# A change to a kernel

A Trainium2 kernel in raw Bass. Each change is traced through the code before it is run; then its result is given, and at the end why.

## The inputs

From the reference program:

~~~python
D_MODEL = 1024
BATCH = 1
SEQ = 512
DEPTH = 2
DEC_BATCH = 8
DEC_SEQ = 8
PAST_LEN = 256
PAGE_SIZE = 128
D_MIX = D_MODEL
D_CONV = D_MIX // 4
N_HEADS = 8
HEAD_DIM = 64
N_KV = 2
GROUP = N_HEADS // N_KV
D_ATT = N_HEADS * HEAD_DIM
D_POOL = D_MIX - D_CONV - D_ATT
N_POOL = 4
POOL_GD = D_POOL // N_POOL
POOL_WINDOWS = (2, 4, 8, 16)
POOL_MAX = 16
CONV_W = 31
L_BLK = 64
TOP_N = 16
WINDOW = 512
Q_BLOCK = 128
DEC_Q_BLOCK = 1
FORCE = 1e4
NEG = -1e30
TINY = 1e-30
ATT_SCALE = HEAD_DIM ** -0.5
D_FF = 2816
N_EXPERTS = 8
TOP_K = 2
D_FF_E = 1408
ALPHA = (2 * DEPTH) ** 0.25
BETA = (8 * DEPTH) ** -0.25
LN_EPS = 1e-5
OFF_GLU = 2 * D_CONV
OFF_Q = OFF_GLU + D_ATT
OFF_KC = OFF_Q + 2 * N_KV * HEAD_DIM
OFF_KS = OFF_KC + 2 * N_KV * HEAD_DIM
OFF_KW = OFF_KS + 2 * N_KV * HEAD_DIM
OFF_GATE = OFF_KW + 3 * N_HEADS
D_IN = OFF_GATE + D_POOL
IN_SPLITS = (OFF_GLU, OFF_Q, OFF_KC, OFF_KS, OFF_KW, OFF_GATE)
kernel_name = 'hymba_conv_nsa_pool_deepnorm_step'
~~~

The reference program's inputs, by name, type and shape:

~~~text
x_prompt: float32 [1, 512, 1024]
x_sample: float32 [8, 8, 1024]
cache_cmp_kv: float32 [2, 20, 128, 2, 2, 64]
cache_slc_kv: float32 [2, 20, 128, 2, 2, 64]
cache_swa_kv: float32 [2, 8, 256, 2, 2, 64]
state_conv: float32 [2, 8, 30, 256]
state_pool: float32 [2, 8, 15, 256]
page_table: int32 [8, 2]
ln_in_g: float32 [1024]
ln_in_b: float32 [1024]
w_in: float32 [2, 1024, 2072]
b_in: float32 [2, 2072]
conv_dw_w: float32 [2, 31, 256]
conv_dw_b: float32 [2, 256]
conv_ln_g: float32 [2, 256]
conv_ln_b: float32 [2, 256]
conv_pw_w: float32 [2, 256, 256]
conv_pw_b: float32 [2, 256]
cmp_pe: float32 [2, 2, 64, 64]
cmp_w: float32 [2, 2, 4096, 64]
pool_w: float32 [2, 4, 64, 64]
pool_scale: float32 [2, 256]
w_out: float32 [2, 1024, 1024]
b_out: float32 [2, 1024]
ln1_g: float32 [2, 1024]
ln1_b: float32 [2, 1024]
ln2_g: float32 [2, 1024]
ln2_b: float32 [2, 1024]
ffn_w_gu: float32 [1, 1024, 5632]
ffn_w_dn: float32 [1, 2816, 1024]
moe_w_router: float32 [1, 1024, 8]
moe_b_router: float32 [1, 8]
moe_w_gu: float32 [1, 8, 1024, 2816]
moe_w_dn: float32 [1, 8, 1408, 1024]
~~~

## The kernel

This version passes the check below. Parts that the changes do not touch are left out, as marked.

~~~python
import concourse.bass as bass
import numpy as np
from concourse import mybir
from contextlib import ExitStack
F32 = mybir.dt.float32
F32R = mybir.dt.float32r
I32 = mybir.dt.int32
ALU = mybir.AluOpType
ACT = mybir.ActivationFunctionType
AX = mybir.AxisListType
P = 128
D = 1024
KD = D // P
SEQ, NB, TB = 512, 8, 8
# ... lines 15 to 29 left out
DFF, DFE, NE = 2816, 1408, 8
NFC = DFF // 256
NEC = 6
CH = 128
ROWS = 2 * TOK
NT = NE + ROWS // CH
# ... lines 36 to 50 left out
PAR, NPAR = columns([("bin", 17), ("cw", 2 * CW), ("cb", 2), ("clg", 2), ("clb", 2), ("pwb", 2), ("psc", 2),
                     ("bo", KD), ("g1", KD), ("b1", KD), ("g2", KD), ("b2", KD)])
CON, NCON = columns([("ident", P), ("invw", 2), ("invt", 2 * PW), ("hmask", NH),
                     ("cbias", 4 * NKV * GRP * NBP), ("spast", PAST), ("snew", NPAIR * NS), ("scmp", NPAIR * NBLK)])
MCON, NMCON = columns([("ustrict", P), ("ones", P), ("rev", NE), ("iota", NE), ("task", NE * NT), ("iota1", P), ("rb", NE)])
def schedule():
    out = [("lm", "lnc"), ("lv", "act")]
    for l in range(DEPTH):
        out += [(f"{n}.{l}", "dve" if n[0] == "a" else "act") for key in ("glu", "kcks", "kwp") for n in TILES[key]]
        out += [(f"gate.{l}", "act"), (f"cmp0.{l}", "dve"), (f"q0.{l}", "act"), (f"q1.{l}", "act"), (f"q2.{l}", "act")]
        out += [(f"cm.{l}", "lnc"), (f"q3.{l}", "act")]
        out += [(f"vt{t}.{l}", "act") for t in range(5)] + [(f"cvar.{l}", "act")]
        out += [(f"cmp1.{l}", "dve"), (f"pm0.{l}", "act"), (f"pm1.{l}", "act"), (f"vct.{l}", "act"), (f"gs.{l}", "dve")]
        out += [(f"pw{c}.{l}", "act") for c in range(2)]
        out += [(f"o{m}.{l}", "dve") for m in range(KD)]
        out += [(f"lm1.{l}", "lnc"), (f"lv1.{l}", "act")]
        if l == 0:
            for c in range(NFC + 1):
                if c < NFC:
                    out += [(f"fg0.{c}", "act"), (f"fu0.{c}", "dve"), (f"fg1.{c}", "act"), (f"fu1.{c}", "dve")]
                if c > 0:
                    out += [(f"fd{m}.{c - 1}", "dve") for m in range(KD)]
            out += [("lm2", "lnc"), ("lv2", "act")]
        else:
            out += [("rl", "act"), ("rt", "dve"), ("ht0", "act"), ("ht1", "act"), ("rk", "dve")] + [(f"ht{t}", "act") for t in range(2, 5)]
    return out
def in_order(eng, own):
    counts = {}
    def done(ins, event=own, start=0):
        ins.then_inc(event, 1)
        counts[id(event)] = counts[id(event)] + 1 if id(event) in counts else 1
        eng.wait_ge(event, start + counts[id(event)])
    return done
def program(nc, a):
    sched = schedule()
    ZI = {name: n for n, (name, _) in enumerate(sched)}
    ctx = ExitStack()
    with ctx:
        def sb(name, width, rows=P, dt=F32):
            return ctx.enter_context(nc.sbuf_tensor(name, [rows, width], dt))
        def in_place_of_next(name, width):
            with nc.sbuf_tensor(name, [P, width], F32R) as t:
                return t
        DHI = in_place_of_next("down_high", 4096)
        INHI = in_place_of_next("in_high", KD * TOK)
        H = sb("h", KD * TOK)
        MHI = in_place_of_next("mixed_high", KD * TOK)
        X = sb("x", KD * TOK)
        HHI = in_place_of_next("h_high", KD * TOK)
        YT = sb("yt", KD * TOK)
        INLO = in_place_of_next("in_low", KD * TOK)
        WHI = in_place_of_next("w_high", 4096)
        WR = [sb("w0", 4096)]
        WMID = in_place_of_next("w_middle", 4096)
        WR.append(sb("w1", 4096))
        WLO = in_place_of_next("w_low", 4096)
        WR.append(sb("w2", 4096))
        HLO = in_place_of_next("h_low", KD * TOK)
        QA = sb("qarena", 5 * D)
        KVZ = sb("kvz", 4 * TOK)
        GHI = in_place_of_next("hidden_high", 4096)
        CA = sb("carena", 4096)
        VG = sb("vtok", 5 * 280)
        UE = sb("uext", 2 * (UP + NB * US))
        GLO = in_place_of_next("hidden_low", KD * TOK)
        PA = sb("parena", 5632)
        DLB = in_place_of_next("down_low", 4096)
        BIAS = sb("bias", NH * SEQ)
        PAR_ = sb("par", DEPTH * NPAR + 2 * KD)
        CON_ = sb("con", NCON)
        MEAN = sb("mean", P)
        MEANC = sb("meanc", P)
        CCT = sb("cct", 2 * NBLK)
        VC = sb("vc", P, rows=NBLK)
        PC = sb("pc", 2 * NBLK)
        CBD = sb("cblocks", NKV * NBP)
        SM = sb("sm", 96)
# ... lines 128 to 134 stand in the diff
        h = H[:, :].rearrange("p (k n) -> p k n", k=KD)
        x = X[:, :].rearrange("p (k n) -> p k n", k=KD)
        yt = YT[:, :].rearrange("p (k n) -> p k n", k=KD)
        conv = X[:, 0:2 * TOK].rearrange("p (c n) -> p c n", c=2)
        sig = X[:, 2 * TOK:4 * TOK].rearrange("p (c n) -> p c n", c=2)
        pooled = sig
        ext = X[:, 4 * TOK:4 * TOK + 2 * EXT].rearrange("p (c n) -> p c n", c=2)
        gT = X[0:24, 4 * TOK + 2 * EXT:5 * TOK + 2 * EXT]
        wgate = X[:, 5 * TOK + 2 * EXT:5 * TOK + 2 * EXT + 192].rearrange("p (k n) -> p k n", k=KD)
        gx = YT[0:24, 4 * EXT + 96:4 * EXT + 96 + NPAIR * P]
        win_a = YT[:, 0:2 * EXT].rearrange("p (c n) -> p c n", c=2)
        win_b = YT[:, 2 * EXT:4 * EXT].rearrange("p (c n) -> p c n", c=2)
        qp = QA[:, 0:GRP * SEQ].rearrange("p (j n) -> p j n", j=GRP)
        qs = QA[:, NKV * GRP * SEQ:].rearrange("p (a b r) -> p a b r", a=NPAIR, b=2)
        kvz = KVZ[:, :].rearrange("p (k n) -> p k n", k=4)
        kc_rows = CA[:, 0:2 * TOK].rearrange("p (c n) -> p c n", c=2)
        cpair = CA[:, :].rearrange("p (s w b g n) -> p s w b g n", s=2, w=2, b=2, g=NPG)
        vg = VG[:, :].rearrange("p (t n) -> p t n", t=5)
        ue = UE[:, :].rearrange("p (c n) -> p c n", c=2)
        cmpt = PA[:, 0:2 * (NBLK + 1) * LB].rearrange("p (c b g l) -> p c b g l", c=2, g=NKV, l=LB // 2)
        pr = [ap.rearrange("p (j n) -> p j n", j=GRP)
              for ap in (PA[:, 0:2048], PA[:, 2048:4096], X[:, 4 * TOK:4 * TOK + 2048], X[:, 0:2048])]
        pcmp = [PC[:, NBLK * i:NBLK * (i + 1)] for i in range(2)]
        ptr = PA[:, 4096:5632].rearrange("p (s n) -> p s n", s=3)
        MIXED = (0, 1, 6, 7, 2, 3, 4, 5)
        tiles = lambda t: t[:, :].rearrange("p (k n) -> p k n", k=KD)
        h_parts = tiles(HHI), tiles(HLO)
        in_parts = tiles(INHI), tiles(INLO)
        in_at = [(WR[1], WMID, 512 + D * i) for i in range(3)] + [(WR[2], WLO, 3 * D)]
        in_raw = [raw[:, at:at + D] for raw, _, at in in_at]
        in_w_low = [low[:, at:at + D] for _, low, at in in_at]
        in_w_high = [WLO[:, D * i:D * (i + 1)] for i in range(3)]
        gate_parts = [WMID[:, 3584 + 192 * i:3584 + 192 * (i + 1)].rearrange("p (k n) -> p k n", k=KD) for i in range(2)]
        cmpw = QA[:, 2048:4096].rearrange("p (l e) -> p l e", e=HD)
        mixed_parts = tiles(MHI), tiles(GLO)
        hid_parts = tuple(t[:, 0:4 * TOK].rearrange("p (s k n) -> p s k n", s=2, k=2) for t in (GHI, GLO))
        hid = PA[:, 5 * TOK:6 * TOK]
        piece_raw = [WR[1][:, D * i:D * (i + 1)] for i in range(4)]
        piece_parts = [(WHI[:, D * i:D * (i + 1)], WLO[:, D * i:D * (i + 1)]) for i in range(4)]
        silu = PA[:, 4 * TOK:5 * TOK]
        sq = PA[:, 5 * TOK:7 * TOK].rearrange("p (s n) -> p s n", s=2)
        hsum = PA[:, 8 * TOK:9 * TOK]
        std = PA[:, 7 * TOK:8 * TOK]
        poolw = CA[:, 2048:2048 + 2 * P].rearrange("p (c n) -> p c n", c=2)
        pww = CA[:, 2048 + 2 * P:2048 + 6 * P].rearrange("p (c n) -> p c n", c=2)
        cstd = CA[:, 2048 + 6 * P:2048 + 6 * P + TOK]
        csq = yt[:, 6:8, :]
        bias = BIAS[:, :].rearrange("p (h n) -> p h n", h=NH)
        cct = CCT[:, :].rearrange("p (c n) -> p c n", c=2)
        ident = CON_[:, 0:P]
        cbias = CON_[:, CON["cbias"]:CON["cbias"] + 256].rearrange("p (i k n) -> p i k n", i=4, n=NBP)
        htok = QA[:, :].rearrange("p (t n) -> p t n", t=5)
        xg = PA[:, 0:D]
        first_rows = PA[:, 0:5 * P].rearrange("p (t n) -> p t n", t=5)
        x_parts = [GLO[:, D * (1 + i):D * (2 + i)].rearrange("p (k n) -> p k n", k=KD) for i in range(2)]
        up_high = MHI, HHI
        up_low = WHI, WMID, WLO
        DN_FREE = [3 - NEC, 4 - NEC, 2 - NEC, 0, 1, 5 - NEC]
        DOWN = [(0, 0), (1, 0), (2, 0), (0, 1), (1, 1), (3, 0)]
        dn_raw = [t[:, 2048 * i:2048 * (i + 1)] for t in (CA, BIAS) for i in range(2)]
        dn_low = [t[:, 2048 * i:2048 * (i + 1)] for t in (GHI, DLB) for i in range(2)]
        dn_high = [DHI[:, 2048 * i:2048 * (i + 1)] for i in range(2)]
        dn_wide = lambda c: 2 * D if c < NEC - 1 else D
        eh_parts = [t.rearrange("p (s k n) -> p s k n", s=2, k=2) for t in (GLO[:, 3 * D:3 * D + 512], MHI[:, 4096:4608])]
        esil = PA[:, 3584:4096].rearrange("p (s n) -> p s n", s=2)
        ehid = PA[:, 4096:4608].rearrange("p (s n) -> p s n", s=2)
        ysb = PA[:, 4608:5632]
        MC = KVZ[:, 0:NMCON]
        RT = KVZ[:, 640:1664]
        wrt = KVZ[:, 1664:1728].rearrange("p (k n) -> p k n", k=KD)
        ygat = [t[:, 2048 * i:2048 * (i + 1)].rearrange("p (w n) -> p w n", w=2) for t in (X, YT) for i in range(2)]
        xf = H[:, 0:2048].rearrange("p (s n) -> p s n", s=2)
        lnrow = UE[:, 0:D], VG[:, 0:D]
        stat = lambda n: lambda t, r: SM[0:r, 4 * (t % 2) + n:4 * (t % 2) + n + 1]
        ysum, center_by, square_sum, rstd = (stat(n) for n in range(4))
        squares_out = H[:, 2048:3072]
        zrow = BIAS[:, 0:D]
        logits = BIAS[0:NE, D:D + TOK]
# ... lines 213 to 217 left out
        def pair(name, rows=P):
# ... lines 219 to 226 left out
        def pieces(name, rows=slice(0, P)):
# ... lines 228 to 230 left out
        def ev(name):
            return ctx.enter_context(nc.semaphore(name))
# ... lines 233 to 235 left out
        w_loaded = [ctx.enter_context(nc.semaphore(f"w_loaded{i}")) for i in range(3)]
        d_loaded = [ctx.enter_context(nc.semaphore(f"d_loaded{i}")) for i in range(4)]
# ... lines 238 to 264 left out
        x_turned, xT_ready, e_full, e_silu, e_hid, eT_full, eT_ready, e_down, e_yout = (
            ctx.enter_context(nc.semaphore(n)) for n in ("x_turned", "xT_ready", "e_full", "e_silu", "e_hid", "eT_full",
# ... lines 267 to 323 left out
        def _(sp):
# ... lines 325 to 328 left out
            sp.dma_start(PT[:, :], a["page_table"]).then_inc(pt_in, 16)
            def load_in(l, i):
                n = l * IN_ALL + i
                if i >= 4:
                    sp.wait_ge(z_full, ZI[in_read[n - 4]] + 1)
                elif l == 1 and i == 0:
                    sp.wait_ge(z_full, ZI[f"fd{KD - 1}.{NFC - 1}"] + 1)
                sp.dma_start(in_raw[n % 4], a["w_in"][l, i]).then_inc(in_loaded[n % 4], 16)
            for i in range(4):
                load_in(0, i)
            sp.dma_start(BIAS[:, :], a["bias"]).then_inc(bias_in, 16)
            sp.wait_ge(pt_in, 16)
            page = [sp.value_load(PT[0:1, n:n + 1], min_val=0, max_val=a["cmp_pages"].shape[1] - 1) for n in range(NB * NPG)]
            def load_pair(l, n):
                if n >= 2:
                    sp.wait_ge(av_done, l * T_L + tiles_through(units.index(("sample", n - 2, None, 1))))
                elif n == 1:
                    sp.wait_ge(z_full, ZI[f"pw1.{l}"] + 1)
                for b in range(2):
                    for g in range(NPG):
                        sp.dma_start(cpair[:, n % 2, 0, b, g, :],
                                     a["slc_pages"][l, bass.ds(page[(2 * n + b) * NPG + g], 1), :, :].rearrange("a p n -> (a p) n")
                                     ).then_inc(pair_in[n % 2], 16)
                sp.dma_start(cpair[:, n % 2, 1], a["swa_pairs"][l, n]).then_inc(pair_in[n % 2], 16)
            def load_piece(l, p):
                if p >= 4:
                    sp.wait_ge(w_low, p - 3)
                if p == pieces_start[l]:
                    sp.wait_ge(z_full, ZI[f"cmp1.{l}"] + 1)
                    sp.wait_ge(h_whole, KD * (l + 1))
                sp.dma_start(piece_raw[p % 4], a["split_w"][p]).then_inc(piece_in[p % 4], 16)
            for l in range(DEPTH):
                for i in range(4 if l == 1 else 0):
                    load_in(l, i)
                sp.wait_ge(in_h_low, KD * (l + 1))
                load_in(l, 4)
                load_in(l, 5)
                sp.dma_start(wgate, a["w_gate"][l]).then_inc(states_in, 16)
                for c in range(2):
                    sp.dma_start(ext[:, c, EP:].rearrange("p (b n) -> p b n", b=NB)[:, :, 0:PW - 1],
                                 a["state_pool"][l, :, c]).then_inc(states_in, 16)
                if l == 1:
                    sp.wait_ge(conv_done, 2)
                    sp.wait_ge(out_state, 16 * 8)
                for c in range(2):
                    sp.dma_start(ue[:, c, UP:].rearrange("p (b n) -> p b n", b=NB)[:, :, 0:CW - 1],
                                 a["state_conv"][l, :, c]).then_inc(states_in, 16)
                sp.dma_start(QA[:, 2048:4096], a["cmp_w"][l, :, 0:2048]).then_inc(cmp_in, 16)
                for i in range(6, 10):
                    load_in(l, i)
                    for b in range(2 * i - 12, 2 * i - 10):
                        for g in range(NPG):
                            at = NBP + b * NBS + g * (PAGE // LB)
                            sp.dma_start(cmpt[:, :, at:at + PAGE // LB],
                                         a["cmp_pages"][l, bass.ds(page[b * NPG + g], 1)].rearrange("a p c n -> (a p) c n")
                                         ).then_inc(pages_in, 16)
                sp.dma_start(cmpt[:, :, NBLK], a["pe"][l]).then_inc(pages_in, 16)
                load_in(l, 10)
                sp.dma_start(poolw, a["pool_w"][l]).then_inc(mixw_in, 16)
                sp.dma_start(pww, a["pw_w"][l]).then_inc(mixw_in, 16)
                for i in range(11, IN_ALL):
                    load_in(l, i)
                sp.wait_ge(z_full, ZI[f"cmp0.{l}"] + 1)
                sp.dma_start(QA[:, 2048:4096], a["cmp_w"][l, :, 2048:4096]).then_inc(cmp_in, 16)
                sp.wait_ge(kc_spread, 8 * (l + 1))
                sp.wait_ge(out_kv, 16 * 6 * (l + 1))
                load_pair(l, 0)
                sp.dma_start(a["out_past"][l], a["swa_cache"][l, :, TB:PAST, :]).then_inc(out_past, 16)
                load_pair(l, 1)
                load_pair(l, 2)
                for p in range(pieces_start[l], pieces_start[l] + 4):
                    load_piece(l, p)
                load_pair(l, 3)
                for p in range(pieces_start[l] + 4, pieces_end[l]):
                    load_piece(l, p)
            sp.wait_ge(out_kv, 16 * 12)
            sp.wait_ge(av_done, T_L * DEPTH)
            sp.dma_start(MC[:, 0:MCON["rb"]], a["mcon"]).then_inc(moe_in, 16)
# ... lines 407 to 413 stand in the diff
                at = slice(0, 1) if t is None else bass.ds(e, 1)
# ... lines 415 to 428 stand in the diff
            load_down(None, 0, None)
            load_down(None, 1, None)
            sp.wait_ge(z_full, ZI["ht4"] + 1)
            sp.wait_ge(xd_zero, 32)
            load_down(None, 2, None)
            sp.wait_ge(out_state, 16 * 16)
# ... lines 435 to 442 stand in the diff
                load_up(e, 4, t)
                load_down(e, 5, t)
                load_up(e, 5, t)
# ... lines 446 to 456 stand in the diff
                sp.dma_start(a["out_y"][t * P:t * P + r, :], xf[0:r, t % 2, :]).then_inc(out_y[t % 2], 16)
            sp.wait_ge(out_y[0], 16 * 3)
            sp.wait_ge(out_y[1], 16 * 2)
            sp.wait_ge(out_past, 16 * DEPTH)
            sp.wait_ge(out_kv, 16 * 12)
            sp.wait_ge(out_state, 16 * 16)
        @block.gpsimd
        def _(pool):
            done = in_order(pool, pool_own)
            done(nc.gpsimd.memset(MEAN[:, :], 1.0 / D))
            done(nc.gpsimd.memset(MEANC[:, :], 1.0 / (2 * P)), ones_set)
            done(nc.gpsimd.memset(ue[:, :, 0:CW - 1], 0.0))
            done(nc.gpsimd.memset(SM[:, :], 0.0))
            done(nc.gpsimd.memset(CBD[:, :], 0.0))
            done(nc.gpsimd.memset(QA[:, NKV * GRP * SEQ:], 0.0), qz_zeroed)
            pool.wait_ge(consts_in, 32)
            for l in range(DEPTH):
                pool.wait_ge(states_in, 16 * 5 * (l + 1))
                for c in range(2):
                    pool.wait_ge(z_free["dve"], freed(f"a{c}.{l}"))
                    pool.dma_start(a["out_conv_p"][l, c], ue[:, c, SEQ:UP]).then_inc(out_state, 16)
                    pool.dma_start(a["out_conv_s"][l, c],
                                   ue[:, c, UP:].rearrange("p (b n) -> p b n", b=NB)[:, :, TB:US]).then_inc(out_state, 16)
                    pool.wait_ge(z_free["act"], freed(f"p{c}.{l}"))
                    pool.dma_start(a["out_pool_p"][l, c], ext[:, c, SEQ:EP]).then_inc(out_state, 16)
                    pool.dma_start(a["out_pool_s"][l, c],
                                   ext[:, c, EP:].rearrange("p (b n) -> p b n", b=NB)[:, :, TB:ES]).then_inc(out_state, 16)
                if l == 0:
                    pool.wait_ge(z_full, ZI[f"fu1.{NFC - 1}"] + 1)
                    done(nc.gpsimd.memset(QA[:, NKV * GRP * SEQ:], 0.0), qz_zeroed)
            pool.wait_ge(av_done, T_L * DEPTH)
            done(nc.gpsimd.memset(zrow, 0.0), zeros_set)
            pool.dma_start(x_dram[ROWS:ROWS + CH, :], zrow).then_inc(xd_zero, 16)
            pool.dma_start(y_dram[ROWS:ROWS + CH, :], zrow).then_inc(xd_zero, 16)
            pool.wait_ge(slot_ready, 1)
            for t in range(5):
                r = P if t < 4 else NS
                pool.wait_ge(z_free["act"], freed(f"ht{t}"))
                for k in range(2):
                    pool.indirect_dma_start(x_dram[:, :], bass.IndirectOffsetOnAxis(SLOT[0:r, 2 * t + k:2 * t + k + 1], 0),
                                            htok[0:r, t, :], None).then_inc(scattered, 16)
            pool.wait_ge(scattered, 160)
            pool.wait_ge(xd_zero, 32)
            pool.wait_ge(task_ready, 1)
            T = pool.value_load(TASK[0:1, 2 * NT:2 * NT + 1], min_val=NE, max_val=NT)
            pool.wait_ge(ln_out, LN_ALL)
            pool.sem_inc(ysb_free, 2)
            with pool.Fori(1, T) as t:
                pool.wait_ge(x_turned, t)
                nxt = pool.value_load(TASK[0:1, bass.ds(t + NT, 1)], min_val=0, max_val=ROWS)
                pool.dma_start(xg, x_dram[bass.ds(nxt, CH), :]).then_inc(x_loaded, 16)
                pool.wait_ge(e_yout, t + 1)
                row = pool.value_load(TASK[0:1, bass.ds(t + (NT - 1), 1)], min_val=0, max_val=ROWS)
                pool.dma_start(y_dram[bass.ds(row, CH), :], ysb).then_inc(y_stored, 16)
                pool.wait_ge(y_stored, t * 16)
                pool.sem_inc(ysb_free, 1)
            pool.wait_ge(x_turned, T)
            nxt = pool.value_load(TASK[0:1, bass.ds(T + NT, 1)], min_val=0, max_val=ROWS)
            pool.dma_start(xg, x_dram[bass.ds(nxt, CH), :]).then_inc(x_loaded, 16)
            def gather(t):
                r = P if t < 4 else NS
                for k in range(2):
                    pool.indirect_dma_start(ygat[t % 4][0:r, k, :], None, y_dram[:, :],
                                            bass.IndirectOffsetOnAxis(SLOT[0:r, 2 * t + k:2 * t + k + 1], 0)
                                            ).then_inc(y_gathered[t % 4], 16)
            pool.wait_ge(y_last, 16)
            pool.wait_ge(last_split, 1)
            for t in range(4):
                gather(t)
            pool.wait_ge(combined, 1)
            gather(4)
        @block.scalar
        def _(act):
            done = in_order(act, act_own)
            def wait_z(name):
                act.wait_ge(z_full, ZI[name] + 1)
            def free_z(ins):
                done(ins, z_free["act"])
            def squares(lm, src, K, sq_):
                i, before = ln_before[lm]
                for k in range(K):
# ... lines 538 to 540 left out
                    done(nc.scalar.activation(sq_[:, k % 2, :], src[:, k, :], ACT.Square), ln_squared)
# ... lines 542 to 544 left out
            def affine(lm, src, dst, K, gname, bname, l, func):
                before = ln_before[lm][1]
                for k in range(K):
                    act.wait_ge(ln_scaled, before + k + 1)
                    g, b = par(gname, l, k), par(bname, l, k)
                    done(nc.scalar.activation(dst[:, k, :], src[:, k, :], func, bias=b, scale=g), ln_out)
            def deviations(lm, lv, src):
                squares(lm, src, KD, sq)
                deviation(lv, std)
            def shifted(lm, src, dst, b):
                for k in range(KD):
                    act.wait_ge(ln_scaled, ln_before[lm][1] + k + 1)
                    done(nc.scalar.activation(dst[:, k, :], src[:, k, :], ACT.Identity, bias=b(k)), ln_out)
            def norm(lm, lv, src, dst, b):
                deviations(lm, lv, src)
                shifted(lm, src, dst, b)
# ... lines 561 to 583 left out
            for l in range(DEPTH):
# ... lines 585 to 628 left out
                for a_ in range(NPAIR):
                    src = gT[:, SEQ + 2 * TB * a_:SEQ + 2 * TB * (a_ + 1)].rearrange("p (b n) -> p b n", b=2)
                    ins = nc.scalar.activation(gx[:, a_ * P:(a_ + 1) * P].rearrange("p (b h n) -> p b h n", b=2, h=NH),
                                               src.unsqueeze(2).to_broadcast([24, 2, NH, TB]), ACT.Copy)
# ... lines 633 to 683 left out
                def turned(copies):
# ... lines 685 to 688 left out
                    for i, (dst, src) in enumerate(copies(n)):
                        ins = nc.scalar.activation(dst, src, ACT.Copy)
# ... lines 691 to 767 left out
            free_z(nc.scalar.activation(flat(logits), pair("rl", NE), ACT.Copy))
            for t in range(5):
# ... lines 770 to 772 left out
                if t == 2:
                    act.wait_ge(route_masks, 1)
                    done(nc.scalar.activation(RT[:, 360:365], RT[:, 365:370], ACT.Exp), gate_exp)
                free_z(nc.scalar.activation(htok[0:r, t, :].rearrange("p (a n) -> p a n", a=2), PS[0:r, b:b + 2, :], ACT.Copy))
            rows = x_parts[0].rearrange("p (a k) n -> p a (k n)", a=2)
            def up_split_high(t, c, parts=(0, 1)):
                k_ = NWC + c
                wide = 4096 if c < NEC - 1 else 2048
                act.wait_ge(w_loaded[k_ % 3], t * (16 * NEC // 3) + 16 * (k_ // 3 + 1))
                for i in parts:
                    half = slice(i * wide // 2, (i + 1) * wide // 2)
# ... lines 784 to 788 left out
            T = act.value_load(TASK[0:1, 2 * NT:2 * NT + 1], min_val=1, max_val=NT)
            with act.Fori(0, T) as t:
# ... lines 791 to 797 left out
                def down_split_high(c):
                    slot, nth = DOWN[c]
                    per_task = 32 if slot < 2 else 16
                    act.wait_ge(d_loaded[slot], t * per_task + 16 * (nth + 1))
                    act.wait_ge(e_down, t * NEC + (c + 1))
                    nc.scalar.activation(dn_high[c % 2][:, 0:dn_wide(c)], dn_raw[slot][:, 0:dn_wide(c)], ACT.Copy).then_inc(dn_high_ready, 1)
# ... lines 804 to 827 left out
            act.wait_ge(e_down, T * NEC + 2)
            act.wait_ge(ysb_free, T + 1)
            nc.scalar.activation(ysb.rearrange("p (a n) -> p a n", a=2), PS[:, 6:8, :], ACT.Copy).then_inc(e_yout, 1)
            row = act.value_load(TASK[0:1, bass.ds(T + (NT - 1), 1)], min_val=0, max_val=ROWS)
            act.wait_ge(e_yout, T + 1)
# ... lines 833 to 840 left out
        def _(dve):
# ... lines 842 to 847 left out
            def center(lm, src, K):
                wait_z(lm)
                for k in range(K):
                    done(V.tensor_tensor(flat(src[:, k, :]), flat(src[:, k, :]), pair(lm), ALU.subtract), ln_centered)
            def scale(lv, src, K, std_):
                dve.wait_ge(z_free["act"], freed(lv))
                done(V.reciprocal(std_, std_))
                for k in range(K):
                    done(V.tensor_tensor(src[:, k, :], src[:, k, :], std_, ALU.mult), ln_scaled)
            def add_up(src, k):
                if k > 0:
                    first = src[:, 0, :] if k == 1 else hsum
                    ins = V.tensor_tensor(hsum, first, src[:, k, :], ALU.add)
# ... lines 861 to 868 left out
            def norm(lm, lv, src, g, l=None):
                center(lm, src, KD)
# ... lines 871 to 874 left out
                for k in range(KD):
                    done(V.scalar_tensor_tensor(out=src[:, k, :], in0=src[:, k, :], scalar=g(k), in1=std,
# ... lines 877 to 884 left out
            for l in range(DEPTH):
# ... lines 886 to 909 left out
                for c in range(2):
                    views = [(conv[:, c, 0:SEQ], lambda k: ue[:, c, k:k + SEQ]),
                             (samples(conv[:, c, SEQ:TOK]), lambda k: samples(ue[:, c, UP:])[:, :, k:k + TB])]
                    for out_, src in views:
                        done(V.tensor_scalar(out_, src(0), par("cw", l, c * CW), par("cb", l, c), ALU.mult, ALU.add))
                    for k in range(1, CW):
                        for i, (out_, src) in enumerate(views):
                            ins = V.scalar_tensor_tensor(out=out_, in0=src(k), scalar=par("cw", l, c * CW + k), in1=out_,
# ... lines 918 to 1130 left out
                                done(V.tensor_tensor(lo, hid, hi.bitcast(F32), ALU.subtract), hid_low)
                                split_low(l, pieces_of[f"fg{m}", c] + 4)
                                split_low(l, pieces_of[f"fu{m}", c] + 4)
                        if c > 0:
                            for m in range(KD):
                                wait_z(f"fd{m}.{c - 1}")
                                if c == 1:
                                    dve.wait_ge(ln_out, ln_done("lm1.0"))
                                    free_z(V.scalar_tensor_tensor(out=flat(x[:, m, :]), in0=flat(h[:, m, :]), scalar=ALPHA,
                                                                  in1=pair(f"fd{m}.{c - 1}"), op0=ALU.mult, op1=ALU.add))
                                else:
                                    free_z(V.tensor_tensor(flat(x[:, m, :]), flat(x[:, m, :]), pair(f"fd{m}.{c - 1}"), ALU.add))
                                if c == NFC:
                                    add_up(x, m)
                            for k in range(2):
                                split_low(l, pieces_of[k, c - 1] + 4)
                    norm("lm2", "lv2", x, lambda k: par("g2", 0, k), 1)
            dve.wait_ge(moe_in, 32)
            mc = lambda name: MC[:, MCON[name]:MCON[name] + NE]
            cols = lambda i: RT[:, 40 * i:40 * i + 40].rearrange("p (t e) -> p t e", e=NE)
            each = lambda i: RT[:, 320 + 5 * i:325 + 5 * i]
            wide = lambda ap: ap.unsqueeze(2).to_broadcast([P, 5, NE])
            rev = mc("rev").unsqueeze(1).to_broadcast([P, 5, NE])
            lg, a1, a2, tmp, rank = (cols(i) for i in range(5))
            m1, m2, r1, ex, g1, g2, nd = each(0), each(1), each(2), each(8), each(3), each(4), each(9)
            dve.wait_ge(moe_rb, 16)
            done(V.memset(RT[:, :], 0.0))
            wait_z("rt")
            bk = z_pair("rt")
            done(V.tensor_tensor(lg[:, 0:4, :], PS[:, bk, 0:32].rearrange("p (t e) -> p t e", e=NE),
                                      mc("rb").unsqueeze(1).to_broadcast([P, 4, NE]), ALU.add))
            free_z(V.tensor_tensor(lg[0:NS, 4, :], PS[0:NS, bk, 32:40], MC[0:NS, MCON["rb"]:MCON["rb"] + NE], ALU.add))
            for a_, m in ((a1, m1), (a2, m2)):
                done(V.tensor_reduce(m, lg, AX.X, ALU.max))
                done(V.tensor_tensor(tmp, lg, wide(m), ALU.is_equal))
                done(V.tensor_tensor(tmp, tmp, rev, ALU.mult))
                done(V.tensor_reduce(r1, tmp, AX.X, ALU.max))
                done(V.tensor_tensor(a_, tmp, wide(r1), ALU.is_equal))
                if a_ is a1:
                    done(V.scalar_tensor_tensor(out=lg, in0=a1, scalar=-BIG, in1=lg, op0=ALU.mult, op1=ALU.add))
            done(V.memset(RT[NS:P, 72:80], 0.0))
            done(V.memset(RT[NS:P, 112:120], 0.0))
            done(V.tensor_tensor(nd, m2, m1, ALU.subtract))
            done(V.tensor_tensor(tmp, a1, a2, ALU.add), route_masks)
            wait_z("rk")
            bk = z_pair("rk")
            cnt, key = RT[:, 200:208], each(5)
            free_z(V.tensor_copy(RT[:, 160:208], PS[:, bk, 0:48]))
            done(V.scalar_tensor_tensor(out=key, in0=rank[:, :, 0], scalar=1.0, in1=tmp[:, :, 0], op0=ALU.add, op1=ALU.mult))
            iota1 = MC[:, MCON["iota1"]:MCON["iota1"] + P]
            for t in range(5):
                done(V.tensor_scalar(first_rows[:, t, :], iota1, key[:, t:t + 1], None, ALU.is_equal), first_picked)
            def before(dst, src, at):
                s0, s1 = RT[:, at:at + 12], RT[:, at + 12:at + 24]
                done(V.tensor_copy(s0[:, 5:12], src[:, 0:7]))
                done(V.tensor_tensor(s1[:, 4:12], s0[:, 4:12], s0[:, 3:11], ALU.add))
                done(V.tensor_tensor(s0[:, 4:12], s1[:, 4:12], s1[:, 2:10], ALU.add))
                done(V.tensor_tensor(dst, s0[:, 4:12], s0[:, 0:8], ALU.add))
            offs = RT[:, 408:416]
            before(offs, cnt, 420)
            done(V.tensor_tensor(rank, rank, offs.unsqueeze(1).to_broadcast([P, 5, NE]), ALU.add))
            for k, a_ in enumerate((a1, a2)):
                done(V.tensor_tensor(tmp, a_, rank, ALU.mult))
                done(V.tensor_reduce(r1, tmp, AX.X, ALU.add))
                ins = V.tensor_copy(SLOT[:, :].rearrange("p (t k) -> p t k", k=2)[:, :, k], r1)
                (done(ins, slot_ready) if k else done(ins))
            nch, cb, ce, hit = RT[:, 450:458], RT[:, 458:466], RT[:, 466:474], RT[:, 474:482]
            done(V.memset(nch, 1.0))
            for m in range(1, -(-TOK // CH)):
                done(V.tensor_scalar(hit, cnt, float(m * CH), None, ALU.is_gt))
                done(V.tensor_tensor(nch, nch, hit, ALU.add))
            before(cb, nch, 490)
            done(V.tensor_tensor(ce, cb, nch, ALU.add))
            tb = lambda i: RT[0:1, 520 + NT * NE * i:520 + NT * NE * (i + 1)].rearrange("p (t e) -> p t e", e=NE)
            over = lambda ap: ap[0:1, :].unsqueeze(1).to_broadcast([1, NT, NE])
            tk = MC[0:1, MCON["task"]:MCON["task"] + NE * NT].rearrange("p (t e) -> p t e", e=NE)
            ind, sel = tb(0), tb(1)
            done(V.tensor_tensor(ind, tk, over(cb), ALU.is_ge))
# ... lines 1209 to 1221 stand in the diff
            done(V.reciprocal(g1, g2))
            done(V.tensor_tensor(g2, g1, ex, ALU.mult))
            T = dve.value_load(TASK[0:1, 2 * NT:2 * NT + 1], min_val=1, max_val=NT)
            def up_split_low(t, c, parts=(0, 1)):
                k_ = NWC + c
                wide = 4096 if c < NEC - 1 else 2048
                for i in parts:
                    half = slice(i * wide // 2, (i + 1) * wide // 2)
                    dve.wait_ge(up_high_ready, t * (2 * NEC) + (2 * c + i + 1))
                    V.tensor_tensor(up_low[k_ % 3][:, half], WR[k_ % 3][:, half], up_high[c % 2][:, half].bitcast(F32),
                                    ALU.subtract).then_inc(up_low_ready, 1)
            def x_split_low(t):
                dve.wait_ge(x_high, t + 1)
                V.tensor_tensor(x_parts[1].rearrange("p (a k) n -> p a (k n)", a=2), PS[:, 0:2, :],
                                x_parts[0].rearrange("p (a k) n -> p a (k n)", a=2).bitcast(F32), ALU.subtract).then_inc(xT_ready, 1)
            up_split_low(0, 0)
            x_split_low(0)
            with dve.Fori(0, T) as t:
                loop = in_order(dve, dve_loop)
                def hidden_low(c):
                    k = 2 if c < NEC - 1 else 1
                    hi, lo = (part[:, c % 2, 0:k, :] for part in eh_parts)
                    dve.wait_ge(eT_high_ready, t * NEC + (c + 1))
                    loop(V.tensor_tensor(lo, PS[:, 4 + c % 2, 0:k * P].rearrange("p (k n) -> p k n", k=k), hi.bitcast(F32), ALU.subtract), eT_ready, t * NEC)
                def down_split_low(c):
                    raw, low, high = (w[:, 0:dn_wide(c)] for w in (dn_raw[DOWN[c][0]], dn_low[DOWN[c][0]], dn_high[c % 2]))
                    dve.wait_ge(dn_high_ready, t * NEC + (c + 1))
                    V.tensor_tensor(low, raw, high.bitcast(F32), ALU.subtract).then_inc(dn_low_ready, 1)
                for c in range(NEC):
                    n = 256 if c < NEC - 1 else P
                    if c + 1 < NEC:
                        up_split_low(t, c + 1)
                    else:
                        up_split_low(t + 1, 0, (0,))
                        down_split_low(c - 1)
                    dve.wait_ge(e_silu, t * NEC + (c + 1))
                    if c >= 2:
                        dve.wait_ge(eT_full, t * NEC + (c - 1))
                    loop(V.tensor_tensor(ehid[:, c % 2, 0:n], esil[:, c % 2, 0:n], PS[:, 2 + c % 2, n:2 * n], ALU.mult), e_hid, t * NEC)
                    if c > 0:
                        hidden_low(c - 1)
                        if c + 1 < NEC:
                            down_split_low(c - 1)
                hidden_low(NEC - 1)
                down_split_low(NEC - 1)
                x_split_low(t + 1)
                up_split_low(t + 1, 0, (1,))
            done(V.memset(SM[:, 88:89], 0.0), last_split)
            dve.wait_ge(lnrow_in, 32)
            def combine(t):
                r = P if t < 4 else NS
                y = htok[0:r, t, :]
                dve.wait_ge(y_gathered[t % 4], 32 * (t // 4 + 1))
                done(V.scalar_tensor_tensor(out=y, in0=ygat[t % 4][0:r, 0, :], scalar=g1[0:r, t:t + 1], in1=y, op0=ALU.mult, op1=ALU.add))
                done(V.scalar_tensor_tensor(out=y, in0=ygat[t % 4][0:r, 1, :], scalar=g2[0:r, t:t + 1], in1=y, op0=ALU.mult, op1=ALU.add,
                                            accum_out=ysum(t, r)))
                done(V.tensor_scalar(center_by(t, r), ysum(t, r), -1.0 / D, None, ALU.mult), combined)
            def finish(t):
                r = P if t < 4 else NS
                y = xf[0:r, t % 2, :]
                dve.wait_ge(dev_ready, t + 1)
                done(V.reciprocal(rstd(t, r), rstd(t, r)))
                if t >= 2:
                    dve.wait_ge(out_y[t % 2], 16 * (t // 2))
                done(V.scalar_tensor_tensor(out=y, in0=htok[0:r, t, :], scalar=center_by(t, r), in1=lnrow[0][0:r, :], op0=ALU.add, op1=ALU.mult))
                done(V.scalar_tensor_tensor(out=y, in0=y, scalar=rstd(t, r), in1=lnrow[1][0:r, :], op0=ALU.mult, op1=ALU.add), fin_ready)
            for t in range(5):
                combine(t)
                if t > 0:
                    finish(t - 1)
            finish(4)
        @block.tensor
        def _(pe):
            M = nc.tensor.matmul
            def take(name):
                n = ZI[name]
                if n >= 4:
# ... lines 1299 to 1313 left out
            def means(lm, src, K, mean):
                product(lm, [(mean[:, :], src[:, k, :]) for k in range(K)])
# ... lines 1316 to 1554 left out
            product("rl", [(wrt[:, k, :], h[:, k, :]) for k in range(KD)], rows=NE, normed=ln_before["lm1.1"][1])
# ... lines 1556 to 1563 left out
            for t in range(5):
                r = P if t < 4 else NS
                last = nc.tensor.transpose(PS[0:r, b, NE * t:NE * (t + 1)], logits[:, t * P:t * P + r], ident[0:NE, 0:NE])
# ... lines 1567 to 1571 left out
            masks = RT[:, 120:160].rearrange("p (t e) -> p t e", e=NE)
            ustrict, ones = MC[:, MCON["ustrict"]:MCON["ustrict"] + P], MC[:, MCON["ones"]:MCON["ones"] + P]
            M(PS[:, b, 0:5 * NE], ustrict, RT[:, 120:160], start=True, stop=False, skip_group_check=True)
            for j in range(5):
                last = M(PS[:, b, NE * (j + 1):6 * NE].rearrange("p (t e) -> p t e", e=NE), ones,
                         masks[:, j, :].unsqueeze(1).to_broadcast([P, 5 - j, NE]), start=False, stop=(j == 4), skip_group_check=True)
# ... lines 1578 to 1590 left out
            T = pe.value_load(TASK[0:1, 2 * NT:2 * NT + 1], min_val=1, max_val=NT)
# ... lines 1592 to 1597 left out
            with pe.Fori(0, T) as t:
# ... lines 1599 to 1646 left out
def constants():
# ... lines 1648 to 1664 left out
    pos = (np.arange(4)[:, None] * P + p[None, :]).T
# ... lines 1666 to 1685 left out
    mcon[:, MCON["rev"]:MCON["rev"] + NE] = NE - np.arange(NE)
    mcon[:, MCON["iota"]:MCON["iota"] + NE] = np.arange(NE)
    mcon[:, MCON["iota1"]:MCON["iota1"] + P] = 1 + np.arange(P)
    mcon[:, MCON["task"]:MCON["task"] + NT * NE] = np.repeat(np.arange(NT), NE)
    return bias.astype(f), con.astype(f), mcon[:, 0:MCON["rb"]].astype(f)
def layout(v):
    out = {}
    tok = np.concatenate([v["x_prompt"].reshape(SEQ, D), v["x_sample"].reshape(NS, D)])
    rows = lambda w: np.ascontiguousarray(w.reshape(-1, P, w.shape[-1]).transpose(1, 0, 2))
    out["xt"] = rows(np.ascontiguousarray(tok.T))
# ... lines 1696 to 1741 left out
    col = lambda a: a.reshape(-1, P).T
# ... lines 1743 to 1753 left out
    out["rb_row"] = v["moe_b_router"].reshape(1, NE)
# ... lines 1755 to 1769 left out
    rows = kv.reshape(DEPTH, 3, 2, NKV, HD, TOK).transpose(1, 0, 5, 2, 3, 4)
# ... lines 1771 to 1778 left out
~~~

## The check

Each version is built for the chip and then run in the instruction-level simulator with its race detector on. The run must end, and the outputs must be finite and agree with the reference within bounds. A version can fail by a data race, a semaphore race, a deadlock, NaN or inf, wrong values, a read of memory that it has not written, or a refusal by the build. The simulator fills memory that was never written with NaN and refuses most reads of bytes that still belong to an earlier tile.

## Change 1, to the kernel above

~~~diff
--- before.py
+++ after.py
@@ -128,7 +128,7 @@
         BQ = sb("bq", 4 * DEPTH)
         PT = sb("pages", NB * NPG, rows=1, dt=I32)
         SLOT = sb("slot", 10, dt=I32)
-        TASK = sb("task", 2 * NT + 1, rows=1, dt=I32)
+        TASK = sb("task", 2 * NT + 2, rows=1, dt=I32)
         PS = ctx.enter_context(nc.psum_tensor("ps", [P, 8, 512], F32))
         x_dram = nc.dram_tensor("sorted_rows", [ROWS + CH, D], F32).ap()
         y_dram = nc.dram_tensor("expert_rows", [ROWS + CH, D], F32).ap()
@@ -407,7 +407,7 @@
             sp.dma_start(wrt, a["w_router"]).then_inc(moe_in, 16)
             sp.dma_start(MC[:, MCON["rb"]:MCON["rb"] + NE], a["rb_row"].broadcast_to([P, NE])).then_inc(moe_rb, 16)
             sp.wait_ge(z_full, ZI["o7.1"] + 1)
-            def load_up(e, c, t):
+            def load_up(e, c, t, rows=P):
                 k = NWC + c
                 slot = WR[k % 3]
                 wide = 4096 if c < NEC - 1 else 2048
@@ -415,14 +415,14 @@
                 src = a["moe_gu"][at, c] if c < NEC - 1 else a["moe_gu_last"][at]
                 if t is not None:
                     sp.wait_ge(e_full, t * NEC + (c + 1))
-                sp.dma_start(slot[:, 0:wide], src.rearrange("a p n -> (a p) n")).then_inc(w_loaded[k % 3], 16)
-            def load_down(e, c, t):
+                sp.dma_start(slot[0:rows, 0:wide], src.rearrange("a p n -> (a p) n")[0:rows]).then_inc(w_loaded[k % 3], 16)
+            def load_down(e, c, t, rows=P):
                 slot, nth = DOWN[c]
                 at = slice(0, 1) if t is None else bass.ds(e, 1)
                 src = a["moe_dn"][at, c]
                 if t is not None:
                     sp.wait_ge(e_down, t * NEC + (DN_FREE[c] + 1 + 2))
-                sp.dma_start(dn_raw[slot][:, 0:dn_wide(c)], src.rearrange("a p n -> (a p) n")[:, 0:dn_wide(c)]).then_inc(d_loaded[slot], 16)
+                sp.dma_start(dn_raw[slot][0:rows, 0:dn_wide(c)], src.rearrange("a p n -> (a p) n")[0:rows, 0:dn_wide(c)]).then_inc(d_loaded[slot], 16)
             load_up(None, 0, None)
             load_up(None, 1, None)
             load_up(None, 2, None)
@@ -435,8 +435,8 @@
             for i in range(2):
                 sp.dma_start(lnrow[i], a["ln_rows"][i:i + 1, :].broadcast_to([P, D])).then_inc(lnrow_in, 16)
             sp.wait_ge(task_ready, 1)
-            T = sp.value_load(TASK[0:1, 2 * NT:2 * NT + 1], min_val=1, max_val=NT)
-            with sp.Fori(0, T) as t:
+            final = sp.value_load(TASK[0:1, 2 * NT + 1:2 * NT + 2], min_val=NE - 1, max_val=NT - 1)
+            def loads(t, rows):
                 e = sp.value_load(TASK[0:1, bass.ds(t, 1)], min_val=0, max_val=NE - 1)
                 e_next = sp.value_load(TASK[0:1, bass.ds(t + 1, 1)], min_val=0, max_val=NE - 1)
                 load_up(e, 3, t)
@@ -446,11 +446,14 @@
                 load_down(e, 3, t)
                 load_up(e_next, 0, t + 1)
                 load_down(e, 4, t)
-                load_up(e_next, 1, t + 1)
-                load_up(e_next, 2, t + 1)
-                load_down(e_next, 0, t + 1)
-                load_down(e_next, 2, t + 1)
-                load_down(e_next, 1, t + 1)
+                load_up(e_next, 1, t + 1, rows)
+                load_up(e_next, 2, t + 1, rows)
+                load_down(e_next, 0, t + 1, rows)
+                load_down(e_next, 2, t + 1, rows)
+                load_down(e_next, 1, t + 1, rows)
+            with sp.Fori(0, final) as t:
+                loads(t, P)
+            loads(final, 1)
             for t in range(5):
                 r = P if t < 4 else NS
                 sp.wait_ge(fin_ready, t + 1)
@@ -1209,13 +1212,14 @@
             done(V.tensor_tensor(sel, tk, over(ce), ALU.is_lt))
             done(V.tensor_tensor(ind, ind, sel, ALU.mult))
             done(V.tensor_tensor(sel, ind, over(mc("iota")), ALU.mult))
-            num = RT[0:1, 800:800 + 2 * NT + 1]
+            num = RT[0:1, 800:800 + 2 * NT + 2]
             done(V.tensor_reduce(num[:, 0:NT], sel, AX.X, ALU.add))
             done(V.tensor_tensor(sel, tk, over(cb), ALU.subtract))
             done(V.scalar_tensor_tensor(out=sel, in0=sel, scalar=float(CH), in1=over(offs), op0=ALU.mult, op1=ALU.add))
             done(V.tensor_tensor(sel, sel, ind, ALU.mult))
             done(V.tensor_reduce(num[:, NT:2 * NT], sel, AX.X, ALU.add))
             done(V.tensor_copy(num[:, 2 * NT:2 * NT + 1], ce[0:1, NE - 1:NE]))
+            done(V.tensor_scalar(num[:, 2 * NT + 1:2 * NT + 2], ce[0:1, NE - 1:NE], -1.0, None, ALU.add))
             done(V.tensor_copy(TASK[:, :], num), task_ready)
             dve.wait_ge(gate_exp, 1)
             done(V.tensor_scalar(g2, ex, 1.0, ALPHA, ALU.add, ALU.mult))
~~~

### Trace

1. Hunks in order.
   - `TASK` grows from 2·NT+1 to 2·NT+2 int32 on one row.
   - `load_up` gains `rows`, which slices `WR[k % 3]` and the source.
   - `load_down` gains `rows` in the same way on `dn_raw[slot]`.
   - On SP, `T` becomes `final`, read from `TASK[2*NT+1]`, and the loop body becomes `loads(t, rows)`.
   - The loop is `Fori(0, final)` with `P`, followed by one `loads(final, 1)`. Five next-task loads take `rows`, while `load_up(e_next, 0, t + 1)` keeps 128 rows.
   - On Vector, `num` widens by one and a `tensor_scalar` writes the last column as `ce[NE-1] - 1`.

2. Shapes. With 512 prompt tokens and 64 sample tokens, TOK = 576, ROWS = 1152 and NT = 8 + 9 = 17. `num` is `RT[0:1, 800:836]`, and `TASK` is [1, 36]. RT is 1024 wide (`KVZ[:, 640:1664]`). The neighbours `tb(0)` and `tb(1)` cover 520..656 and 656..792, so nothing overlaps. The copy `V.tensor_copy(TASK[:, :], num)` is 36 to 36.

3. Is column 35 written before it is read? The new `tensor_scalar` writes `num[:, 35:36]` under `done`, which waits on Vector's own event. The copy to TASK comes next and increments `task_ready`. SP has `sp.wait_ge(task_ready, 1)` directly before the load of `final`. The writer precedes the reader.

4. Operands of the new instruction: fp32 SBUF in and out, both on partition 0, with immediate -1.0. `ce` was finished under `done`, several completed instructions earlier. The same-engine read-after-write that the Trainium skill's VectorE page warns about is covered by the wait inside `done`. The default event's count grows by one, and `in_order` computes later targets from its own dictionary, so they shift together.

5. Range of `final`. `nch` starts at 1.0 for each of 8 experts, so ce[7] ≥ 8 and `final` ≥ 7 = NE - 1. The chunk total is at most 8 + 1152/128 = 17, so `final` ≤ 16 = NT - 1. Both declared bounds hold, and small integers convert exactly to int32.

6. Trip count. The old loop ran t = 0..T-1. The new one runs 0..T-2 and then `loads(T-1)`. For T = 8 that is trips 0..6 plus t = 7. For T = 17 it is 0..15 plus 16. The number and order of DMAs are the same, and each still adds 16. The waits `t * NEC + (c + 1)` take the same values: the t = 7 call waits for `e_full` at 46, 47, 48 and then 49, 50, 51 for the next task.

7. Does an index run out at the tail? `TASK[0:1, bass.ds(t + 1, 1)]` with t = 16 reads element 17, the start row of task 0, which is `(0 - cb[0]) * CH + offs[0]` = 0. That lies in 0..7. For T < 17 element T has no indicator set, so it is 0. Neither case reads the new element 35. These are the same reads as in the old last trip.

8. Are any of the five narrowed loads needed in full by real work? In the last call, `load_up(e,3..5,t)` and `load_down(e,5)`, `(e,3)`, `(e,4)` use the default P. The narrowed ones carry t+1 = T.
   - On Vector the next-task work in trip T-1 is `up_split_low(t + 1, 0, (0,))`, `x_split_low(t + 1)` and `up_split_low(t + 1, 0, (1,))`. All weight reads there are chunk 0, in the slot of `NWC + 0`, and chunk 0 stays 128 rows.
   - Chunks 1 and 2 of task T are split by Vector only as `up_split_low(t, c + 1)` in a trip T that does not exist.
   - `down_split_low(c)` uses t only, so down chunks 0, 1 and 2 of task T are not read there.

9. Could ScalarE read more of task T? Its loop body is mostly left out. The printed `down_split_high` waits with `t * per_task + 16 * (nth + 1)`, hence the current task. After the loop it prints only the last `ysb` evacuation. If a left-out line split chunk 1 ahead, rows 1..127 would hold finite weights of an earlier load, and no later product for a real task could use them. The semaphore still reaches its value, since each DMA adds 16.

10. Could the earlier chunk in a slot be overwritten too soon? For slot 0 of down, DOWN[3] = (0, 1) is the second use. `load_down(e_next, 0, t + 1)` waits for `e_down` ≥ (t+1)·6 + (-3) + 1 + 2 = (t+1)·6, unchanged. The up slots keep their `e_full` waits. A one-row DMA finishes sooner but starts no earlier, and it touches a subset of the old bytes. No new access pair arises.

11. DMA legality. Source [128, wide] sliced `[0:rows]` gives [1, 4096], [1, 2048] or [1, dn_wide]; the destination has the same shape, starts at partition 0 and is contiguous. With fewer engines the Trainium skill's DMA page has HWDGE's sequencer post the remainder, so the full 16 still arrives. The descriptor count is tiny.

12. Is the final register usable outside the loop? `loads(final, 1)` issues its own `value_load`s after the loop. `final` is a loaded value like `T`, which Scalar uses after its loop in `act.wait_ge(e_down, T * NEC + 2)` and `bass.ds(T + (NT - 1), 1)`. SP holds 16 `page` values besides. Two more loaded values arise, and the register limit is not stated.

13. Space. The large arrays: H, X, YT 55296; WR 49152; QA 20480; KVZ 9216; CA 16384; VG 5600; UE about 6768; PA 22528; BIAS 16384; together 201808. PAR 1096, CON about 4392, MEAN and MEANC 1024, CCT 320, VC 512, PC 320, CBD about 64, SM 384, BQ 32, PT 64, SLOT 40 and TASK 144 bring it to about 210200. Some constants are inferred, as their definitions are left out. Against about 208 KiB usable, four more bytes fit. `TASK` is the last SBUF tensor printed, so no aliased pair moves.

14. After the loop, do the stores meet the narrowed loads? `out_y` reads `xf` in H, `ygat` lies in X and YT, and the row constants are in UE and VG. WR, CA and BIAS are not touched by these.

15. Weighing. No fault was found. The riskiest new access is the one-row load into WR and `dn_raw` for task T. It is closed by `up_split_low(t + 1, 0, ...)` being Vector's only lookahead on weights, with chunk 0 left at full height. What remains is the left-out Scalar and Tensor loops and the builder's registers. The forecast is that the version passes.

Verdict before the run: it passes the check (chance of passing: 90 in 100).

### Result

The version failed with a semaphore race.

~~~text
SemaphoreRace: The program ends on core 0 but no engine of the core is ordered after these semaphore increments. Wait for each on core 0 before the program ends (a plain Pool drain also waits for Pool's own DMAs):
  semaphore $101 w_loaded1: SP (I-921) (incremented it to 400)
  semaphore $102 w_loaded2: SP (I-929) (incremented it to 400)
  semaphore $103 d_loaded0: SP (I-935) (incremented it to 400)
  semaphore $104 d_loaded1: SP (I-949) (incremented it to 400)
  semaphore $105 d_loaded2: SP (I-943) (incremented it to 208)
~~~

## Trying a fix

At program end, no engine is ordered after the last increments of `w_loaded1`, `w_loaded2`, `d_loaded0`, `d_loaded1` and `d_loaded2`. They belong to the five narrowed loads of `loads(final, 1)`. With 12 tasks, 12·32 + 16 = 400 and 12·16 + 16 = 208, so each is a prefetch for task 12, which no trip consumes. The parent left these increments unwaited too, but its 128-row loads were likely covered by SP's later `out_y` stores over the same engines. `loads(final, 1)` narrows the loads, which likely breaks that incidental cover. Step 11 counts the 16 increments but asks for no waiter. A repair can wait for all five final counts. SP holds `final` and issues the loads, so the waits fit directly after that call. `w_loaded0` is not named.

~~~diff
--- before.py
+++ after.py
@@ -455,4 +455,10 @@
                 loads(t, P)
             loads(final, 1)
+            for c in (1, 2):
+                k = NWC + c
+                sp.wait_ge(w_loaded[k % 3], (final + 1) * (16 * NEC // 3) + 16 * (k // 3 + 1))
+            for c in range(3):
+                slot, nth = DOWN[c]
+                sp.wait_ge(d_loaded[slot], (final + 1) * (32 if slot < 2 else 16) + 16 * (nth + 1))
             for t in range(5):
                 r = P if t < 4 else NS
~~~

The five waits use ScalarE's own printed count formulas with the task number `final + 1`, giving 400 four times and 208 once, the numbers in the message. No increment follows these counts, so none is left uncounted. The loads are already issued when SP waits, so no cycle arises. The new risks are registers for the wait expressions and a second fault that this report hid; both look small, since the loads already use expressions in `final + 1`. Chance of passing: 90 in 100.

The patched version passed the check.

The run confirms that waiting for the five final counts closes the report. This cures the fault: the narrowed loads stay, and SP now outlasts them. What is given up is that the `out_y` stores may no longer be issued while those loads are still in flight. No run tested why the parent passed, so "incidental cover" remains a guess. The patched version was not run on a chip.

## Why change 1 failed

The rule comes from the message: a DMA's semaphore increment must have an engine ordered after it before the program ends, even when nobody needs the data. What protected the parent is not settled by the runs: full-height transfers followed by the `out_y` stores, or the checker's treatment of a `Fori` body. Whether a transfer or increment outliving the program harms a chip is not settled by the code or the messages.

The trace in hindsight. Step 8 reached the deciding fact, that chunks 1 and 2 of task T are split by Vector only "in a trip `T` that does not exist", and `down_split_low(c)` "uses t only". It was used only to show that nobody reads the bytes; the other half, that nobody waits for those increments, was not drawn. Step 9 accepted "The semaphore still reaches its value", and step 11 "the full 16 still arrives", without asking which wait consumes it.

Step 6 matched totals and order with the old loop and treated that as equivalence, though the last trip had become separate instructions with narrower transfers. Step 14 checked only bytes after the loop. Step 15 is the false step: it says "No fault was found" and lists as remaining only left-out loops and registers, while the five last increments were left with no engine ordered after them. Before the patched version, SP's closing waits named `out_y`, `out_past`, `out_kv` and `out_state`, never `w_loaded` or `d_loaded`. Comparing each last count with the last task's highest printed wait on the same semaphore would have shown 16 left over for any T.

To carry over. When a last trip is peeled from a loop that prefetches, or its transfers are narrowed, compare each prefetch's final semaphore value with the highest value any engine waits for before the program ends. A surplus is a warning and not yet a failure, since the parent left the same 16 over on each of the five semaphores and passed. For any DMA's increment, also one whose data nobody needs, this check asks that some engine be ordered after it before the program ends; a wait for the final value gives that order directly.
